# A change to a kernel

A Trainium2 kernel in Tile. Each change is traced through the code before it is run; then its result is given, and at the end why.

## The inputs

From the reference program:

~~~python
D_MODEL = 2048
BATCH = 1
SEQ = 512
DEPTH = 1
DEC_BATCH = 8
DEC_SEQ = 8
PAST_LEN = 2048
PAGE_SIZE = 128
N_HEADS = 16
HEAD_DIM = 64
KV_HEADS = 4
Q_PER_KV = N_HEADS // KV_HEADS
ATT_WIDTH = N_HEADS * HEAD_DIM
KV_WIDTH = KV_HEADS * HEAD_DIM
CMP_BLOCK = 32
SEL_BLOCK = 64
CMP_PER_SEL = SEL_BLOCK // CMP_BLOCK
N_SEL = 16
WINDOW = 512
Q_BLOCK = 128
SCALE = HEAD_DIM ** -0.5
D_RNN = 1024
RNN_BLOCKS = 16
RNN_BLOCK_DIM = D_RNN // RNN_BLOCKS
CONV_W = 4
LRU_C = 8.0
IN_SIZES = (ATT_WIDTH, 6 * KV_WIDTH, 3 * N_HEADS, ATT_WIDTH, D_RNN, D_RNN, D_MODEL, D_MODEL)
IN_COLS = 2 * ATT_WIDTH + 6 * KV_WIDTH + 3 * N_HEADS + 2 * D_RNN + 2 * D_MODEL
EPS = 1e-6
NEG = -1e30
TINY = 1e-30
kernel_name = 'nsa_rglru_gated_hybrid_step'
~~~

The reference program's inputs, by name, type and shape:

~~~text
x_prompt: float32 [1, 512, 2048]
x_sample: float32 [8, 8, 2048]
cache_cmp: float32 [1, 160, 128, 2, 4, 64]
cache_sel: float32 [1, 160, 128, 2, 4, 64]
cache_win: float32 [1, 8, 512, 2, 4, 64]
state_h: float32 [1, 8, 1024]
state_conv: float32 [1, 8, 3, 1024]
page_table: int32 [8, 16]
norm_g: float32 [1, 2048]
w_in: float32 [1, 2048, 9776]
q_norm_g: float32 [1, 64]
k_norm_g: float32 [1, 3, 64]
w_cmp: float32 [1, 32, 2, 64]
conv_w: float32 [1, 4, 1024]
conv_b: float32 [1, 1024]
w_rg: float32 [1, 16, 64, 64]
b_rg: float32 [1, 1024]
w_ig: float32 [1, 16, 64, 64]
b_ig: float32 [1, 1024]
lru_lambda: float32 [1, 1024]
w_att_out: float32 [1, 1024, 2048]
w_rnn_out: float32 [1, 1024, 2048]
w_out: float32 [1, 2048, 2048]
~~~

## The kernel

This version passes the check below. Parts that the changes do not touch are left out, as marked.

~~~python
from contextlib import ExitStack
import numpy as np
import concourse.bass as bass
import concourse.tile as tile
from concourse import mybir
from concourse.bass import ds
from concourse._compat import with_exitstack
F = mybir.dt.float32
R = mybir.dt.float32r
I32 = mybir.dt.int32
AF = mybir.ActivationFunctionType
OP = mybir.AluOpType
AX = mybir.AxisListType
VLAG = 4
KEPT = 3
# ... lines 16 to 26 stand in the diff
SEQ = 512
DB = 8
DT = 8
NT = 576
HF = 288
KG = 4
HD = 64
# ... lines 34 to 38 left out
EPS = 1e-6
CST = {}
def _constants():
    cols, at = [], 0
    def add(name, a):
# ... lines 44 to 46 left out
        cols.append(a)
# ... lines 48 to 54 left out
    add("halves", np.stack([p < 64, p >= 64], 1))
# ... lines 56 to 62 left out
    tt = p % 8
    s = np.arange(8)
    add("snew", np.where(s[None, :] > tt[:, None], NEG, 0.0))
# ... lines 66 to 73 left out
def column_tiles():
# ... lines 75 to 77 left out
    tiles = [(("gn",), off["gn"] + np.arange(48))]
# ... lines 79 to 87 left out
        for rp in range(2):
# ... lines 89 to 92 left out
        tiles.append((("rg", c), off["rg"] + c * 128 + np.arange(128)))
# ... lines 94 to 96 left out
def nsa_rglru_step(ctx, tc, a, o):
    nc = tc.nc
    T, V, A, G, S = nc.tensor, nc.vector, nc.scalar, nc.gpsimd, nc.sync
    PS = bass.MemoryType.PSUM
    ctx.enter_context(tc.manual_schedule())
    cp = ctx.enter_context(tc.tile_pool(name="cp", bufs=1))
    wp = ctx.enter_context(tc.tile_pool(name="wp", bufs=1))
    xp = ctx.enter_context(tc.tile_pool(name="xp", bufs=1))
    ep = ctx.enter_context(tc.tile_pool(name="ep", bufs=1))
# ... lines 106 to 109 left out
    def bank(tag):
        t = ps.tile([128, 512], F, tag=tag, name=tag, bufs=banks[tag])
        current[tag] = (current[tag] + [t])[-banks[tag]:]
        return t
# ... lines 114 to 117 left out
    cq = cqs.enter_context(tc.tile_pool(name="cq", bufs=1))
# ... lines 119 to 124 left out
        at, n = CST[name]
        return cst[:, at:at + n]
    def P(name, i=0):
        return par[:, PAR[name][0] + i:PAR[name][0] + i + 1]
    ident = C("ident")
    tg_d = {(w, j): dp.tile([128, NT], F, name=f"tg_{w}_{j}") for w in range(2) for j in range(16)}
    sg_d = {j: dp.tile([128, NT], F, name=f"sg_{j}") for j in range(8)}
    ot_d = {g: dp.tile([128, 2, 512], F, name=f"ot_{g}") for g in range(KG)}
    kc_d = {b: dp.tile([128, 4, 64], F, name=f"kc_{b}") for b in range(KEPT, DB)}
    m_d = {k: dp.tile([128, NT], F, name=f"m_{k}") for k in range(16)}
    gs_d = dp.tile([48, 64], F, name="gs_d")
    tiles = []
    for n, (kind, cols) in enumerate(column_tiles()):
        src = a["w_gn"] if kind[0] == "gn" else a["w_in"]
        units = [src[h] if kind[0] == "gn" else src[n - 1, h] for h in range(2)]
        tiles.append((kind, len(cols), units))
    AHEAD = 3
    for j in range(16 + AHEAD):
        if j < 16:
            tiles.append((("ur", j), 128, [a["w_rnn"][j]]))
        if j >= AHEAD:
            tiles.append((("ua", j - AHEAD), 128, [a["w_att"][j - AHEAD]]))
    for j in range(YSTD):
        tiles.append((("y", j), 128, [a["w_out"][j, 0], a["w_out"][j, 1]]))
    for j in range(YSTD, 16, 2):
        tiles.append((("Y", j), 128, [None] * 7))
    slots, wunits, unit_of = [], [], {}
    for n, (kind, m, units) in enumerate(tiles):
        base = len(slots)
        if n == 0:
            continue
        if kind[0] == "Y":
            for u in range(7):
                slots.append((n, 0, u))
                unit_of[n, u] = len(wunits)
                wunits.append((n, u, base - 2 + u))
            continue
        for h in range(2):
            for u in range(len(units)):
                slots.append((n, h, u))
        if n == 1:
# ... lines 166 to 171 stand in the diff
    WRAW, WHL = 2, 3
    raw, whl = {}, {}
    def w_load(k):
        if k >= len(wunits):
            return
        n, u, _ = wunits[k]
        if tiles[n][0][0] == "Y":
            return
        t = wp.tile([128, 8, 128], F, tag="raw", name="raw", bufs=WRAW)
        S.dma_start(t, tiles[n][2][u])
        raw[k] = t
    def w_high(k):
        n, u, _ = wunits[k]
        hi = wp.tile([128, 8, 128], R, tag="whi", name="whi", bufs=WHL)
        lo = wp.tile([128, 8, 128], R, tag="wlo", name="wlo", bufs=WHL)
        A.activation(hi, raw[k], AF.Copy)
        whl[n, u] = (hi, lo)
    def w_low(k):
        n, u, _ = wunits[k]
        hi, lo = whl[n, u]
        V.tensor_sub(lo, raw.pop(k), hi.bitcast(F))
# ... lines 193 to 201 stand in the diff
    warm = stp.tile([128, 1], F, name="warm")
    busy = stp.tile([128, 512], R, name="busy")
    V.memset(busy.bitcast(F), 0.0)
    G.memset(warm, 0.0)
    A.activation(warm, warm, AF.Square)
    idle = bank("t")
# ... lines 208 to 211 left out
    gn_raw, gnw = [], []
    for u in range(2):
        gn_raw.append(stp.tile([128, 8, 48], F, name=f"gnr{u}"))
        gnw.append(stp.tile([128, 8, 112], R, name=f"gnw{u}"))
        G.memset(gnw[u][:, :, 48:64].bitcast(F), 0.0)
# ... lines 217 to 222 stand in the diff
        if c == 0:
            S.dma_start(xs[c][:, 0], xin[c][:, 0])
            S.dma_start(gn_raw[0], tiles[0][2][0])
            S.dma_start(xs[c][:, 1], xin[c][:, 1])
        else:
            S.dma_start(xs[c], xin[c])
        if c in (1, 4):
            w_load(c == 4)
# ... lines 231 to 241 stand in the diff
            x = xs[c][:, b]
            xh[k] = xp.tile([128, NT], R, tag="xh", name="xh", bufs=16)
            xl[k] = xp.tile([128, NT], R, tag="xl", name="xl", bufs=16)
            A.activation(xh[k], x, AF.Copy, scale=P("ng", k))
            V.scalar_tensor_tensor(xl[k], x, P("ng", k), xh[k].bitcast(F), OP.mult, OP.subtract)
            if k in (0, 7):
                gn_split(k // 7)
            if k in (3, 9):
# ... lines 250 to 257 stand in the diff
    rstd = cp.tile([128, NT], F, name="rstd")
    e2 = cq.tile([128, NT], F, name="e2")
    e2t = cq.tile([128, 4], F, name="e2t")
    gq8 = cp.tile([128, 1], F, name="gq8")
    V.tensor_scalar_mul(gq8, P("gq"), 0.125)
    def x_mean(h):
        hs = slice(h * HF, h * HF + HF)
        b = bank("m")
        T.matmul(b[:, :HF], ones, xsum[:, hs], start=True, stop=True)
        V.tensor_scalar(rstd[:, hs], b[:, :HF], 1.0 / D, EPS, op0=OP.mult, op1=OP.add)
    def x_norm():
        V.tensor_scalar_mul(e2, rstd, EPS)
        b = bank("m")
        for i in range(4):
            T.matmul(b[:, 2 * i:2 * i + 2], xsum[:, i * 128:i * 128 + 128], ones[:, :2], start=True, stop=True)
        V.tensor_scalar(e2t, b[:, :8].rearrange("p (i two) -> p i two", two=2)[:, :, 0], EPS / D, EPS * EPS,
                        op0=OP.mult, op1=OP.add)
        A.activation(rstd, rstd, AF.Sqrt)
# ... lines 276 to 291 stand in the diff
    vn = ap.tile([128, 2, 2, 64], F, name="vn")
    osm = cp.tile([128, 8, 64], F, name="osm")
# ... lines 294 to 301 stand in the diff
    def evac(kind, h, b):
        hs = slice(h * HF, h * HF + HF)
        z = b[:, :HF]
        name = kind[0]
        if name == "Y":
            y_evac(kind[1], kind[2], z)
            return
        if name == "gn":
            if h == 0:
                held["gn"] = etile("gn")
            t = held["gn"]
            A.activation(t[:48, hs], b[:48, :HF], AF.Copy)
            V.tensor_add(t[:48, hs], t[:48, hs], b[64:112, :HF])
            if h == 1:
                def sigmoids():
                    V.tensor_mul(t[:48], t[:48], rstd[:48])
                    A.activation(t[:48], t[:48], AF.Tanh, scale=0.5)
                    V.tensor_scalar(t[:48], t[:48], 0.5, 0.5, op0=OP.mult, op1=OP.add)
                at(NORM + 2, sigmoids)
                def gates():
                    m = bank("m")
                    for i in range(4):
                        T.transpose(m[:, i * 48:i * 48 + 48], t[:48, i * 128:i * 128 + 128], ident[:48, :48])
                    V.tensor_copy(gT.rearrange("p i c -> p (i c)"), m[:, :192])
                at(NORM + 4, gates)
                def rows():
                    S.dma_start(gs_d, t[:48, 512:576])
                    for br in range(3):
                        S.dma_start(gR[:, br, :], gs_d[br * 16:br * 16 + 16, :].rearrange("g (t b) -> (g t) b", b=8))
                at(NORM + 4, rows)
# ... lines 332 to 343 stand in the diff
            if early:
                scaled = max(NORM + 3, now[0] + 1)
                at(scaled, lambda: V.tensor_mul(t, t, rstd))
                after = scaled + 1 - now[0]
            row = g if name == "c" else KG + g
            store(lambda: S.dma_start(o["kv"][row], t), after + 1)
            if name == "v":
                def vt():
                    for br in range(2):
                        V.tensor_copy(vn[(g % 2) * 64:(g % 2) * 64 + 64, g // 2, br, :], t[br * 64:br * 64 + 64, 512:576])
                    m = bank("t")
                    for k in range(4):
                        T.transpose(m[:, k * 128:k * 128 + 128], t[:, k * 128:k * 128 + 128], ident)
                    v = ap.tile([128, 4, 2, 2, 64], R, tag="v", name="v", bufs=VB)
                    src = m.rearrange("p (k br d) -> p k br d", k=4, br=2)
                    A.activation(v[:, :, :, 0, :], src, AF.Copy)
                    V.tensor_sub(v[:, :, :, 1, :], src, v[:, :, :, 0, :].bitcast(F))
                    VV[g] = v
                at(now[0] + after, vt)
            else:
                def comp():
                    pr = etile("pr")
                    G.tensor_tensor(pr[:, :512].rearrange("p (n j) -> p n j", j=32),
# ... lines 367 to 376 stand in the diff
                    at(now[0] + 1, total)
                at(now[0] + after, comp)
# ... lines 379 to 393 stand in the diff
            n0 = min(SEQ - h * HF, HF)
            if h == 0:
                for hl in range(2):
                    Q[g, rp * 2 + hl] = ap.tile([128, SEQ], R, tag="q", name="q", bufs=8)
                held["qsq"] = etile("qsq")
            sq = held["qsq"]
            ts = slice(h * HF, h * HF + n0)
            for hl in range(2):
                q = Q[g, rp * 2 + hl]
                me, other = slice(hl * 64, hl * 64 + 64), slice(64 - hl * 64, 128 - hl * 64)
                A.activation(q[me, ts], b[me, :n0], AF.Copy, scale=gq8[me])
                V.scalar_tensor_tensor(q[other, ts], b[me, :n0], gq8[me], q[me, ts].bitcast(F), OP.mult, OP.subtract)
            A.activation(sq[:, ts], b[:, :n0], AF.Square)
# ... lines 407 to 422 stand in the diff
        elif name == "gm":
            _, w, j = kind
# ... lines 425 to 442 stand in the diff
            c = kind[1]
            if h == 0:
                xr = rp_["p"].tile([128, 608], F, tag="xr", name="xr", bufs=2)
                held["xr"] = xr
                G.memset(xr[:, 0:3], 0.0)
# ... lines 448 to 466 stand in the diff
            j = kind[1]
            if h == 0:
                held["ur", j] = etile("ur")
            V.scalar_tensor_tensor(held["ur", j][:, hs], gates_in[1, j][:, hs], 1.0, z, OP.add, OP.mult)
        elif name == "ua":
            j = kind[1]
            t, m = gates_in[0, j], held["ur", j]
            V.scalar_tensor_tensor(t[:, hs], t[:, hs], 1.0, z, OP.add, OP.mult)
            G.tensor_tensor(m[:, hs], m[:, hs], t[:, hs], op=OP.add)
            if h == 0:
                mh[j] = xp.tile([128, NT], R, tag="xh", name="mh", bufs=16)
                ml[j] = xp.tile([128, NT], R, tag="xl", name="ml", bufs=16)
            if h == 1:
                S.dma_start(m_d[j], m)
            A.activation(mh[j][:, hs], m[:, hs], AF.Copy)
            V.tensor_sub(ml[j][:, hs], m[:, hs], mh[j][:, hs].bitcast(F))
        elif name == "y":
            j = kind[1]
            t = res_in[j][:, j % 2]
            V.scalar_tensor_tensor(t[:, hs], z, 0.25, t[:, hs], OP.mult, OP.add)
            if h == 1:
                store(lambda: S.dma_start(o["y"][j], t), 1)
    def norms(g):
        k, v, rq = held["k"], held["ksq"], held["rq"]
        cc, sq = held["cc"]
        m = bank("m")
        T.matmul(m[:, :16], C("bones"), sq, start=True, stop=True)
        V.tensor_scalar(sq, m[:, :16], 1.0 / HD, EPS, op0=OP.mult, op1=OP.add)
        A.activation(sq, sq, AF.Sqrt)
        A.activation(rq, rq, AF.Sqrt)
        A.activation(v, v, AF.Sqrt)
        m = bank("t")
        T.transpose(m[:16, :128], cc, ident)
        vc = VCB[g % 2]
        A.activation(vc[:16, 0, :], m[:16, 64:128], AF.Copy)
        V.tensor_sub(vc[:16, 1, :], m[:16, 64:128], vc[:16, 0, :].bitcast(F))
        VC[g] = vc
        def small():
            V.reciprocal(sq, sq)
            V.reciprocal(rq, rq)
            RQ[g] = rq
            kc2 = pp["p"].tile([128, 32], R, tag="kc2", name="kc2", bufs=2)
            kc = pp["p"].tile([128, 16], F, tag="kc", name="kc", bufs=2)
            lo = slice(0, 64)
            V.scalar_tensor_tensor(kc[lo], cc[lo], P("gk0")[lo], sq[lo], OP.mult, OP.mult)
            for hl in range(2):
                d = slice(hl * 64, hl * 64 + 64)
                A.activation(kc2[d, 0:16], kc[lo], AF.Copy)
            for hl in range(2):
                d = slice(hl * 64, hl * 64 + 64)
                V.tensor_sub(kc2[d, 16:32], kc[lo], kc2[lo, 0:16].bitcast(F))
            KC[g] = kc2
        def root(h):
            hs = slice(h * HF, h * HF + HF)
            V.reciprocal(v[:, hs], v[:, hs])
            V.scalar_tensor_tensor(k[:, hs], k[:, hs], P("gk12"), v[:, hs], OP.mult, OP.mult)
            if h == 1:
                store(lambda: S.dma_start(o["kv"][2 * KG + g], k))
# ... lines 525 to 532 stand in the diff
            V.tensor_sub(kl[me], k[me, :SEQ], kh[me].bitcast(F))
            V.tensor_sub(kl[other], k[me, :SEQ], kh[me].bitcast(F))
            K[g, br] = (kh, kl)
        for n, f in enumerate((small, lambda: root(0), lambda: root(1), lambda: split(0), lambda: split(1), lambda: ready.add(g))):
            if n in FULL:
                full.add(now[0] + 1 + n)
            at(now[0] + 1 + n, f)
# ... lines 540 to 549 stand in the diff
    pgroups = []
    for g in range(KG):
        for i in range(4):
            for br in range(3):
                x = Group()
# ... lines 555 to 557 left out
                x.P = {}
                pgroups.append(x)
    CE = {}
    def c_first(g):
        s = bank("s")
# ... lines 563 to 566 left out
        e = pp["p"].tile([128, 4, 4, 16], F, tag="ce", name="ce", bufs=1)
        sm = pp["p"].tile([128, 2, 4, 4], F, tag="csm", name="csm", bufs=2)
# ... lines 569 to 571 left out
        for i in range(4):
            V.tensor_tensor(e[:, i], s5[:, i, :, 0], vb[:, i, None, :].to_broadcast([128, 4, 16]), op=OP.add)
# ... lines 574 to 577 left out
        V.tensor_sub(e3, e3, m3[:, 0, :, None].to_broadcast([128, 16, 16]))
        V.tensor_mul(e3, e3, RQ[g].rearrange("p i r -> p (i r)")[:, :, None].to_broadcast([128, 16, 16]))
        A.activation(e3, e3, AF.Exp)
    def c_second(g):
# ... lines 582 to 584 left out
        for i in range(4):
            V.tensor_mul(e[:, i], e[:, i], vis[:, i, None, :].to_broadcast([128, 4, 16]))
# ... lines 587 to 589 left out
        V.tensor_mul(sm[:, 1], sm[:, 1], gT[:, :, g * 4:g * 4 + 4])
    def p_scores(x, part):
# ... lines 592 to 594 left out
        rq = RQ[g]
        if br == 0:
# ... lines 597 to 600 left out
            V.tensor_mul(pc[:, :, 0:16], e[:, i], sm[:, 1, i, :, None].to_broadcast([128, 4, 16]))
            return
        kh, kl = K[g, br - 1]
        z = C("z")[:, 384 - i * 128:512]
        sm = pp["p"].tile([128, 4, 2], F, tag="sm", name="sm", bufs=8)
        r0 = part * 2
        for r in (r0, r0 + 1):
# ... lines 608 to 614 stand in the diff
        for r in (r0, r0 + 1):
            p = x.P[r]
            A.activation(p[:, :n], p[:, :n], AF.Exp, bias=sm[:, 1, r - r0:r - r0 + 1], scale=rq[:, i, r:r + 1],
                         accum_out=sm[:, 2, r - r0:r - r0 + 1])
        def scale():
            V.reciprocal(sm[:, 3], sm[:, 2])
            V.tensor_mul(sm[:, 3], sm[:, 3], gT[:, i, br * 16 + g * 4 + r0:br * 16 + g * 4 + r0 + 2])
            for r in (r0, r0 + 1):
                p = x.P[r]
                G.tensor_scalar(p[:, :n], p[:, :n], sm[:, 3, r - r0:r - r0 + 1], 1.0, op0=OP.mult, op1=OP.mult)
        scales.append(scale)
    def p_turn(x, kt):
        t = bank("t")
# ... lines 628 to 634 stand in the diff
        x.T = getattr(x, "T", {})
        x.T[kt] = (hi, lo)
    obank, scales = {}, []
    def p_out(x, kt):
        g, i, br = x.g, x.i, x.br
        if br == 0:
            obank["p"] = bank("o")
        ob = obank["p"]
        hi, lo = x.T.pop(kt)
        v = VC[g].rearrange("p h d -> p (h d)") if br == 0 else VV[g][:, kt, br - 1].rearrange("p h d -> p (h d)")
        T.matmul(ob, v, hi, start=br == 0, stop=False)
        T.matmul(ob, v, lo, start=False, stop=br == 2 and kt == i)
        if br == 2 and kt == i:
            tmp = etile("ot")[:64, :512]
            A.activation(tmp, ob[64:128, :], AF.Copy)
            res = pp["p"].tile([128, 2, 128], F, tag="ores", name="ores", bufs=2)
            for par_ in range(2):
                def pick(t):
                    return t.rearrange("p (rp par q) -> p rp par q", rp=2, par=2)[:, :, par_, :]
                V.tensor_add(res[par_ * 64:par_ * 64 + 64], pick(ob[0:64, :]), pick(tmp[:, :]))
            store(lambda: S.dma_start(ot_d[g][:, :, i * 128:i * 128 + 128], res), 1)
    def prompt_steps():
        order = [0, 1] + [j for k in range(2, len(pgroups), 3) for j in ((k, k + 1) if k % 12 == 11 else (k + 1, k)) + (k + 2,) if j < len(pgroups)]
        scores = [(k, part) for k in order for part in range(pgroups[k].parts)]
        blocks = [(k, kt) for k, x in enumerate(pgroups) for kt in range(x.kts)]
        done_at, pend = {}, []
        ia = ic = step = 0
        while ic < len(blocks) or pend:
# ... lines 663 to 669 left out
            if ic < len(blocks) and len(pend) < 2:
                k, kt = blocks[ic]
                if done_at.get(k, step) < step - 1:
                    p_turn(pgroups[k], kt)
                    pend.append((step, pgroups[k], kt))
# ... lines 675 to 686 left out
            yield moved
    def live(k, cur):
        if cur >= len(pgroups):
            return True
        if pgroups[k].br:
# ... lines 692 to 705 stand in the diff
            V.reciprocal(sq[:, hs], sq[:, hs])
            V.scalar_tensor_tensor(z2[:, hs], z2[:, hs], gq8, sq[:, hs], OP.mult, OP.mult)
        for n, f in enumerate((mean, lambda: root(0), lambda: root(1))):
            at(now[0] + 1 + n, f)
    def q_batch(x):
        x.q = pp["s"].tile([128, 192], F, tag="qb", name="qb", bufs=1)
        G.memset(x.q, 0.0)
        for c in range(2):
            for gl in range(2):
                me = slice(gl * 64, gl * 64 + 64)
                off = c * 128 + gl * 32
                V.tensor_copy(x.q[me, off:off + 32].rearrange("p (r t) -> p r t", t=8), zs[me, c, :, x.b:64:8])
        x.qh = pp["s"].tile([128, 192], R, tag="qh", name="qh", bufs=2)
        x.ql = pp["s"].tile([128, 192], R, tag="ql", name="ql", bufs=2)
        A.activation(x.qh, x.q, AF.Copy)
# ... lines 721 to 723 left out
    batches = [Batch() for _ in range(DB)]
    for b, x in enumerate(batches):
        x.b = b
        x.P, x.T, x.V, x.K, x.cr = {}, {}, {}, {}, {}
    ids = {}
    def page(b, n, use):
        if n == 0:
            _, ids[use] = nc.values_load_multi_w_load_instructions(
# ... lines 732 to 734 left out
    def c_load(x, n):
        t = pp["p"].tile([128, 4, 128], F, tag="cr", name="cr", bufs=3)
        S.dma_start(t, a["cmp"][ds(page(x.b, n, "c"), 1)].rearrange("o p c f -> p (o c) f"))
        x.cr[n] = t
    def c_weigh(x, n):
        v = x.cr[n].rearrange("p c (n j) -> p c n j", j=32)
# ... lines 741 to 754 stand in the diff
        A.activation(x.sq, x.kvx[:, 0:2, 8:72], AF.Square)
        for c, new in ((0, kn), (2, vn)):
            for br in range(2):
                G.tensor_copy(x.kvx[:, c:c + 2, br * 72:br * 72 + 8], new[:, :, br, x.b:64:8])
    def c_norm(x):
        sq = x.sq
        m = bank("m")
        T.matmul(m[:, :128], C("bones"), sq.rearrange("p c n -> p (c n)"), start=True, stop=True)
        x.m = m
    def c_root(x):
        sq, m = x.sq, held_bank("m", x.m)
        V.tensor_scalar(sq.rearrange("p c n -> p (c n)"), m[:, :128], 1.0 / HD, EPS, op0=OP.mult, op1=OP.add)
        A.activation(sq, sq, AF.Sqrt)
    def c_keys(x):
        V.reciprocal(x.sq, x.sq)
        V.scalar_tensor_tensor(x.kvx[:, 0:2, 8:72], x.kvx[:, 0:2, 8:72], P("gk0"), x.sq, OP.mult, OP.mult)
# ... lines 771 to 773 left out
    def x_scores(x):
        m = bank("m")
        s_scores(m[:, :80], x, lambda c: x.kvx[:, c, :])
        x.m = m
    def x_exp(x):
        m = held_bank("m", x.m)
        x.e = pp["s"].tile([128, 80], F, tag="se", name="se", bufs=3)
        x.sm = pp["s"].tile([128, 24], F, tag="ssm", name="ssm", bufs=3)
# ... lines 782 to 791 left out
    def x_sum(x):
        m = bank("m")
        T.matmul(m[:, :64], C("rsum"), x.e[:, 8:72], start=True, stop=True)
        x.m = m
    def x_select(x):
# ... lines 797 to 806 left out
        x.bias = pp["s"].tile([128, 32], F, tag="sbias", name="sbias", bufs=2)
        V.tensor_scalar(x.bias, imp, -1.5, NEG, op0=OP.is_gt, op1=OP.mult)
# ... lines 809 to 827 left out
    def k_split(x, n):
        t = kraw.pop((x.b, n))
        kh = pp["s"].tile([128, 2, 256], R, tag="skh", name="skh", bufs=KB)
        kl = pp["s"].tile([128, 2, 256], R, tag="skl", name="skl", bufs=KB)
        A.activation(kh, t, AF.Copy)
        G.tensor_tensor(kl, t, kh.bitcast(F), op=OP.subtract)
        x.K[n] = kh, kl
    def k_scores(x, n):
        if n % 2 == 0:
            x.s = bank("s")
        kh, kl = x.K.pop(n)
        dst = x.s[:, n % 2 * 256:n % 2 * 256 + 256]
        for c in range(2):
            q = slice(c * 64, c * 64 + 128)
            T.matmul(dst, x.qh[:, q], kh[:, c, :], start=c == 0, stop=False)
            T.matmul(dst, x.ql[:, q], kh[:, c, :], start=False, stop=False)
            T.matmul(dst, x.qh[:, q], kl[:, c, :], start=False, stop=c == 1)
# ... lines 845 to 851 stand in the diff
                                   x.bias[:, n2 * 8:n2 * 8 + 8, None].to_broadcast([128, 8, 64]), 1.0, -3.0e38,
                                   OP.add, OP.max, sm[:, 4 + n2:5 + n2])
        else:
            V.tensor_tensor_reduce(p[:, :8], s[:, :8], C("wm"), 1.0, -3.0e38, OP.add, OP.max, sm[:, 9:10])
            V.tensor_tensor_reduce(p[:, 8:], s[:, 8:], C("zero").to_broadcast([128, 504]), 1.0, -3.0e38, OP.add, OP.max, sm[:, 11:12])
# ... lines 857 to 862 left out
    def s_exp(x, n2):
        sm, e = x.sm, x.e
        if n2 < 5:
            p = x.P[n2]
# ... lines 867 to 879 left out
    def p_scale(x, n2):
        G.tensor_scalar(x.P[n2], x.P[n2], x.sm[:, 23:24] if n2 == 4 else x.sm[:, 22:23], 1.0, op0=OP.mult, op1=OP.mult)
    def s_turn(x, n2):
        t = x.t = bank("t")
        if n2 < 5:
            for k in range(4):
                T.transpose(t[:, k * 128:k * 128 + 128], x.P[n2][:, k * 128:k * 128 + 128], ident)
        else:
            T.transpose(t[:80, 0:128], x.e, ident)
            for c in range(2):
# ... lines 890 to 896 stand in the diff
            A.activation(pt[:, :, :, 0, :], src, AF.Copy)
            V.tensor_sub(pt[:, :, :, 1, :], src, pt[:, :, :, 0, :].bitcast(F))
        else:
            src = t[:80, 0:128].rearrange("p (c q) -> p c q", c=2)
            A.activation(pt[:80, 0, :, 0, :], src, AF.Copy)
            V.tensor_sub(pt[:80, 0, :, 1, :], src, pt[:80, 0, :, 0, :].bitcast(F))
            v = ap.tile([128, 2, 2, 2, 128], R, tag="v", name="vx", bufs=VB)
            src = t[:80, 128:384].rearrange("p (c d) -> p c d", c=2)
            A.activation(v[:80, 0, :, 0, :], src, AF.Copy)
            V.tensor_sub(v[:80, 0, :, 1, :], src, v[:80, 0, :, 0, :].bitcast(F))
            x.V[-1] = ([v[:, 0]],)
# ... lines 908 to 914 stand in the diff
            v = ap.tile([128, 2, 2, 2, 128], R, tag="v", name="sv", bufs=VB)
            parts = [(v, src)]
            x.V[n] = ([v[:, u] for u in range(2)], parts)
        for v, src in parts:
            A.activation(v[:, :, :, 0, :], src, AF.Copy)
# ... lines 920 to 922 left out
    def s_out(x, n):
        if n < 0:
            x.o = bank("o")
        ob = held_bank("o", x.o)
        pt = x.T[n // 2 if n >= 0 else 5]
        v = x.V.pop(n)[0]
        rows = slice(0, 128) if n >= 0 else slice(0, 80)
        for u in range(2 if n >= 0 else 1):
            k = n % 2 * 2 + u if n >= 0 else 0
            for c in range(2):
                T.matmul(ob[:, c * 256:c * 256 + 256], pt[rows, k, c].rearrange("p h q -> p (h q)"),
                         v[u][rows, c].rearrange("p h d -> p (h d)"), start=n < 0 and c == 0,
                         stop=n == 9 and u == 1, skip_group_check=True)
    def s_sum(x):
        ob = held_bank("o", x.o)
        t1 = etile("t1")[:, :256].rearrange("p (c d) -> p c d", c=2)
        t2 = etile("t2")[:, :256].rearrange("p (c d) -> p c d", c=2)
        v = ob.rearrange("p (c h d) -> p c h d", c=2, h=2)
        A.activation(t1, v[:, :, 0, :], AF.Copy)
        V.tensor_add(t2, v[:, :, 1, :], t1)
        x.t2 = t2
    def s_fin(x):
        m = bank("m")
# ... lines 946 to 948 left out
    def s_put(x):
        m = held_bank("m", x.m)
        for gl in range(2):
            for pr in range(2):
                src = m[gl * 64:gl * 64 + 64, :128].rearrange("p (c gg rp par t) -> p c gg rp par t", c=2, gg=2, rp=2, par=2)[:, :, gl, :, pr, :]
# ... lines 954 to 1009 left out
        for t, _, _, f, args in ev:
# ... lines 1011 to 1049 left out
        V.tensor_tensor(y, lam, s, op=OP.max)
        A.activation(y, y, AF.Exp, scale=-1.0)
# ... lines 1052 to 1173 left out
        for t, pool, tag, to in ((e, "h", "hr", t13), (f, "p", "t42", t42)):
# ... lines 1175 to 1180 left out
        tag, bufs = ("ya", 2) if c and par_ else ("yr", 3)
# ... lines 1182 to 1212 left out
    def y_product(n, j, u):
# ... lines 1214 to 1217 left out
        wh, wl = whl[n, u]
# ... lines 1219 to 1224 left out
    def y_evac(j, u, z):
        r = res_in[j].rearrange("p c (h t) -> p (c h) t", h=2)
        to = {0: r[:, 1:], 1: r[:, 1:2], 2: r[:, 0:1], 3: r[:, 3:], 4: r[:, 1:], 5: r[:, 1::2], 6: r[:, 2:3]}[u]
# ... lines 1228 to 1238 left out
    slot_of = {0: 0}
# ... lines 1240 to 1245 left out
    evs = []
    gbs = {}
    HS = slice(0, HF), slice(HF, NT)
    def gn_products(c):
        for k in (2 * c, 2 * c + 1):
# ... lines 1251 to 1253 left out
            for h in range(2):
                if k == 0:
                    gbs["gn", h] = bank("s")
                T.matmul(gbs["gn", h][:112, :HF], w, xh[k][:, HS[h]], start=k == 0, stop=False, skip_group_check=True)
            for h in range(2):
                T.matmul(gbs["gn", h][:48, :HF], w[:, :48], xl[k][:, HS[h]], start=False, stop=k == 15, skip_group_check=True)
        if c == 7:
            for h in range(2):
                evs.append((tiles[0][0], h, gbs["gn", h]))
    def first_products(s):
# ... lines 1264 to 1267 left out
        for k in (2 * s, 2 * s + 1):
            wh, wl = whl[1, k // 8]
            for h in range(2):
                if k == 0:
                    gbs[h] = bank("g")
                T.matmul(gbs[h][:, :HF], wh[:, k % 8, :], xh[k][:, HS[h]], start=k == 0, stop=False)
                T.matmul(gbs[h][:, :HF], wl[:, k % 8, :], xh[k][:, HS[h]], start=False, stop=False)
                T.matmul(gbs[h][:, :HF], wh[:, k % 8, :], xl[k][:, HS[h]], start=False, stop=k == 15)
        if s == 7:
            for h in range(2):
                evs.append((tiles[1][0], h, gbs[h]))
    for n, t in enumerate(tiles):
        if t[0][0] == "Y":
            y_plan(n, t[0][1])
# ... lines 1282 to 1287 stand in the diff
            sample_n = next(ssteps, None)
    at(slot_of[last_q] + 20, q_sample)
    for b in range(DB):
        at(20 + 4 * b, lambda b=b: S.dma_start(o["wink"][b], a["wink"][b]))
        at(22 + 4 * b, lambda b=b: S.dma_start(o["winv"][b], a["winv"][b]))
    for s, (n, h, u) in enumerate(slots):
        now[0] = s
        kind, m, units = tiles[n]
        if s == slot_of[first_r]:
            for _ in psteps:
                pass
            for _ in ssteps:
# ... lines 1300 to 1303 left out
            att.close()
            cqs.close()
            rp_["h"] = ctx.enter_context(tc.tile_pool(name="hp", bufs=1))
            rp_["s"] = ExitStack()
            rp_["p"] = rp_["s"].enter_context(tc.tile_pool(name="rp", bufs=1))
            rnn_begin()
        if s == slot_of[first_u] - 9:
# ... lines 1311 to 1313 left out
            rp_["s"].close()
            rp_["s"] = ExitStack()
            rp_["p"] = rp_["s"].enter_context(tc.tile_pool(name="up", bufs=1))
            for ct in range(8):
                at(s + 3 * ct // 2, lambda ct=ct: oa_make(ct))
        if s == slot_of[first_y]:
            for e in evs:
                evac(*e)
            evs.clear()
            rp_["s"].close()
            rp_["p"] = ctx.enter_context(tc.tile_pool(name="yp", bufs=1))
        ws = []
        while wnext < len(wunits) and wunits[wnext][2] <= s:
            w_high(wnext)
            ws.append(wnext)
            wnext += 1
        for f in scales:
            f()
        scales.clear()
        for f in later.pop(s, []):
# ... lines 1334 to 1339 stand in the diff
            x_norm()
        if s < slot_of[first_r]:
            if not prompt_done:
                prompt_done = next(psteps, None) is None and s >= sample_from
                if s >= PG and s not in full:
                    at(s, lambda: next(pages, None), True)
                if prompt_done:
                    sample_from = s + 1
                    ssteps = sample_steps()
                    for _ in pages:
                        pass
                    pp["stack"].close()
                    pp["s"] = att.enter_context(tc.tile_pool(name="sp", bufs=1))
            else:
                sample_work(s + 0.5)
        if kind[0] == "Y":
            for e in evs:
                evac(*e)
            evs.clear()
# ... lines 1359 to 1362 left out
        for n2 in range(n, len(tiles)):
            if slot_of[n2] > s + 3:
                break
            name, j = tiles[n2][0][0], tiles[n2][0][-1]
            if name in ("ua", "ur") and "p" in rp_ and s >= slot_of[first_u] - 9 and (name == "ur", j) not in gates_in:
                t = gates_in[name == "ur", j] = rp_["p"].tile([128, NT], F, tag="tgi", name="tgi", bufs=4)
                S.dma_start(t, tg_d[int(name == "ur"), j])
            if name in ("y", "Y") and j not in res_in and s >= slot_of[first_y]:
                j -= j % 2
                res_in[j] = res_in[j + 1] = rp_["p"].tile([128, 2, NT], F, tag="res", name="res", bufs=2)
                S.dma_start(res_in[j], xin[j // 2])
        for e in evs:
            evac(*e)
        evs = []
        for f in behind.pop(s, []):
# ... lines 1378 to 1383 stand in the diff
            continue
        wh, wl = whl[n, u]
        last = u == len(units) - 1
        for step, (h2, k) in enumerate([(h, k) for k in range(8)]):
            kk = u * 8 + k
            name = kind[0]
            if kk == 0:
                gbs[h2] = bank("g")
            gb = gbs[h2]
            hs = slice(h2 * HF, h2 * HF + HF)
            if step == 4 and ssteps is not None and s < slot_of[first_r]:
# ... lines 1395 to 1401 left out
            else:
                r_h, r_l = xh[kk], xl[kk]
            T.matmul(gb[:, :HF], wh[:, k, :], r_h[:, hs], start=kk == 0, stop=False)
            T.matmul(gb[:, :HF], wh[:, k, :], r_l[:, hs], start=False, stop=False)
            T.matmul(gb[:, :HF], wl[:, k, :], r_h[:, hs], start=False, stop=last and k == 7)
            if last and k == 7:
                evs.append((kind, h2, gb))
    now[0] = len(slots)
    for e in evs:
# ... lines 1411 to 1414 left out
_OUT = {
    "y": (16, 128, NT), "kv": (12, 128, NT), "wink": (8, 128, 2, 512), "winv": (8, 128, 4, 256),
    "h": (128, 8, 9), "cv": (128, 8, 9, 3),
}
def _layout(x):
# ... lines 1420 to 1423 left out
    tiles = column_tiles()
# ... lines 1425 to 1459 left out
def _results(q):
# ... lines 1461 to 1478 left out
    cc = np.ascontiguousarray
# ... lines 1480 to 1492 left out
~~~

## The check

Each version is built for the chip and then run in the instruction-level simulator with its race detector on. The run must end, and the outputs must be finite and agree with the reference within bounds. A version can fail by a data race, a semaphore race, a deadlock, NaN or inf, wrong values, a read of memory that it has not written, or a refusal by the build. The simulator fills memory that was never written with NaN and refuses most reads of bytes that still belong to an earlier tile. Tile gives a tile its slot at its first write; tiles of one tag take their slots in the order in which the code first writes them, while other ready work may be reordered; a deadlock over slots is found when the kernel is built.

## Change 1, to the kernel above

~~~diff
--- before.py
+++ after.py
@@ -16,11 +16,12 @@
 NORM = 15
 BASE = 2.0
 SQS = 4
+TURN = 5
 WARM = 9
 KEEP = 5, 3, 3, 2, 1
 KB, KS, KO = 2, 2, 0
 FULL = (0, 1)
-CF, PG = 18, 22
+CF, PG = 18, 25
 YSTD = 4
 SCH = 22, 38, 66, 5
 D = 2048
@@ -166,6 +167,8 @@
             slots += [(n, 1, u) for u in (0, 1, 0, 1)]
             wunits += [(n, 0, -2), (n, 1, -1)]
             continue
+        if n == TURN:
+            slots[base:] = [(n, h, u) for u in range(2) for h in range(2)]
         for u in range(len(units)):
             at = base - 2 if len(units) == 1 else (base - 3 if u == 0 else base - 1)
             wunits.append((n, u, at))
@@ -193,9 +196,13 @@
     def w_split(k):
         w_high(k)
         w_low(k)
+    def etile(name):
+        return ep.tile([128, NT], F, tag="e", name=name, bufs=5)
     xin = a["xT"]
     xh, xl = {}, {}
     S.dma_start(par, a["par"])
+    att = ExitStack()
+    ap = att.enter_context(tc.tile_pool(name="ap", bufs=1))
     st = ExitStack()
     stp = st.enter_context(tc.tile_pool(name="stp", bufs=1))
     xsum = stp.tile([128, NT], F, name="xsum")
@@ -217,6 +224,9 @@
     def gn_split(u):
         A.activation(gnw[u][:, :, :48], gn_raw[u], AF.Copy)
         V.tensor_sub(gnw[u][:, :, 64:], gn_raw[u], gnw[u][:, :, :48].bitcast(F))
+    ones = stp.tile([128, 128], F, name="ones")
+    G.memset(ones, 1.0)
+    sqs = [stp.tile([128, NT], F, tag="sq", name="sq", bufs=5) for _ in range(5)]
     xs = {}
     for c in range(8):
         xs[c] = stp.tile([128, 2, NT], F, name="xs", tag="xs", bufs=8)
@@ -231,11 +241,22 @@
         if c == 3:
             S.dma_start(gn_raw[1], tiles[0][2][1])
     def square(c):
-        A.activation(xs[c], xs[c], AF.Square)
-        if c:
-            V.tensor_add(xs[0], xs[0], xs[c])
-        if c == 7:
-            V.tensor_add(xsum, xs[0][:, 0], xs[0][:, 1])
+        for b in range(2):
+            if c + b == 0:
+                A.activation(xsum, xs[0][:, 0], AF.Square)
+                continue
+            sq = sqs[(2 * c + b) % 5]
+            A.activation(sq, xs[c][:, b], AF.Square)
+            V.tensor_add(xsum, xsum, sq)
+    def x_scale(k):
+        x = xs[k // 2][:, k % 2]
+        V.scalar_tensor_tensor(x, x, P("ng", k), rstd, OP.mult, OP.mult)
+    def x_turn(k):
+        x = xs[k // 2][:, k % 2]
+        xh[k] = xp.tile([128, NT], R, tag="xh", name="xh", bufs=16)
+        xl[k] = xp.tile([128, NT], R, tag="xl", name="xl", bufs=16)
+        A.activation(xh[k], x, AF.Copy)
+        V.tensor_sub(xl[k], x, xh[k].bitcast(F))
     for c in range(8):
         for b in range(2):
             k = 2 * c + b
@@ -250,8 +271,6 @@
                 w_split(k // 9)
                 w_load(2 + k // 9)
     S.dma_start(cst, a["const"])
-    ones = stp.tile([128, 128], F, name="ones")
-    G.memset(ones, 1.0)
     S.dma_start(pt_sb, a["page_table"])
     S.dma_start(wcs, a["wcs"])
     S.dma_start(wcp, a["wcp"])
@@ -276,16 +295,12 @@
         for h in range(2):
             hs = slice(h * HF, h * HF + HF)
             at(NORM + h, lambda hs=hs: V.reciprocal(rstd[:, hs], rstd[:, hs]), True)
-    att = ExitStack()
-    st.close()
-    ap = att.enter_context(tc.tile_pool(name="ap", bufs=1))
     pp = {"stack": ExitStack()}
-    pp["p"] = pp["stack"].enter_context(tc.tile_pool(name="pp", bufs=1))
     later, behind = {}, {}
     def at(slot, fn, last=False):
         (behind if last else later).setdefault(slot, []).append(fn)
     now = [0]
-    gT = pp["p"].tile([128, 4, 48], F, name="gT")
+    gT = ap.tile([128, 4, 48], F, name="gT")
     gR = ap.tile([128, 3, DB], F, name="gR")
     zs = ap.tile([128, 2, 4, 64], F, name="zs")
     kn = ap.tile([128, 2, 2, 64], F, name="kn")
@@ -294,8 +309,6 @@
     VB = 2
     K, Q, VV, KC, VC, RQ = {}, {}, {}, {}, {}, {}
     zk = {}
-    def etile(name):
-        return ep.tile([128, NT], F, tag="e", name=name, bufs=5)
     def store(fn, delay=2):
         at(now[0] + delay, fn)
     held = {}
@@ -332,12 +345,9 @@
         elif name in ("c", "v"):
             g = kind[1]
             if h == 0:
-                held[name] = etile(name), now[0] < NORM + 3
+                held[name] = etile(name), g == 0
             t, early = held[name]
-            if early:
-                A.activation(t[:, hs], z, AF.Copy)
-            else:
-                V.tensor_mul(t[:, hs], z, rstd[:, hs])
+            A.activation(t[:, hs], z, AF.Copy)
             if h == 0:
                 return
             after = 1
@@ -367,10 +377,10 @@
                                     t[:, :512].rearrange("p (n j) -> p n j", j=32),
                                     wcp[:, None, :].to_broadcast([128, 16, 32]), op=OP.mult)
                     def total():
-                        cc = pp["p"].tile([128, 16], F, tag="cc", name="cc", bufs=2)
+                        cc = ap.tile([128, 16], F, tag="cc", name="cc", bufs=2)
                         V.tensor_reduce(cc, pr[:, :512].rearrange("p (n j) -> p n j", j=32), axis=AX.X, op=OP.add)
                         def square():
-                            sq = pp["p"].tile([128, 16], F, tag="sq16", name="sq16", bufs=2)
+                            sq = ap.tile([128, 16], F, tag="sq16", name="sq16", bufs=2)
                             A.activation(sq, cc, AF.Square)
                             held["cc"] = (cc, sq)
                         at(now[0] + 1, square)
@@ -379,15 +389,18 @@
         elif name == "k":
             g = kind[1]
             if h == 0:
-                held["k"] = pp["p"].tile([128, NT], F, tag="kt", name="kt", bufs=1)
-                held["ksq"] = pp["p"].tile([128, NT], F, tag="ksq", name="ksq", bufs=1)
+                held["k"] = ap.tile([128, NT], F, tag="kt", name="kt", bufs=1)
+                held["ksq"] = ap.tile([128, NT], F, tag="ksq", name="ksq", bufs=1)
             t, sq = held["k"], held["ksq"]
             A.activation(t[:, hs], z, AF.Copy)
             A.activation(sq[:, hs], z, AF.Square)
             def ms():
                 m = bank("m")
                 T.matmul(m[:, :HF], C("bones"), sq[:, hs], start=True, stop=True)
-                V.scalar_tensor_tensor(sq[:, hs], m[:, :HF], 1.0 / HD, e2[:, hs], OP.mult, OP.add)
+                if g == 0:
+                    V.scalar_tensor_tensor(sq[:, hs], m[:, :HF], 1.0 / HD, e2[:, hs], OP.mult, OP.add)
+                else:
+                    V.tensor_scalar(sq[:, hs], m[:, :HF], 1.0 / HD, EPS, op0=OP.mult, op1=OP.add)
             at(now[0] + 2, ms)
         elif name == "q":
             g, rp = kind[1], kind[2]
@@ -407,16 +420,23 @@
             if h == 1:
                 gl = g % 2
                 for hl in range(2):
-                    A.activation(zs[gl * 64:gl * 64 + 64, g // 2, rp * 2 + hl, :], b[hl * 64:hl * 64 + 64, n0:HF], AF.Copy)
+                    to, zq = zs[gl * 64:gl * 64 + 64, g // 2, rp * 2 + hl, :], b[hl * 64:hl * 64 + 64, n0:HF]
+                    if g == 0:
+                        V.tensor_mul(to, zq, rstd[hl * 64:hl * 64 + 64, SEQ:])
+                    else:
+                        A.activation(to, zq, AF.Copy)
                 def msq():
                     if rp == 0:
-                        held["rq"] = pp["p"].tile([128, 4, 4], F, tag="rq", name="rq", bufs=2)
+                        held["rq"] = ap.tile([128, 4, 4], F, tag="rq", name="rq", bufs=2)
                     rq = held["rq"]
                     m = bank("m")
                     for i in range(4):
                         T.matmul(m[:, 2 * i:2 * i + 2], sq[:, i * 128:i * 128 + 128], C("halves"), start=True, stop=True)
-                    V.scalar_tensor_tensor(rq[:, :, rp * 2:rp * 2 + 2], m[:, :8].rearrange("p (i r) -> p i r", r=2), 1.0 / HD,
-                                           e2t[:, :, None].to_broadcast([128, 4, 2]), OP.mult, OP.add)
+                    q2, m2 = rq[:, :, rp * 2:rp * 2 + 2], m[:, :8].rearrange("p (i r) -> p i r", r=2)
+                    if g == 0:
+                        V.scalar_tensor_tensor(q2, m2, 1.0 / HD, e2t[:, :, None].to_broadcast([128, 4, 2]), OP.mult, OP.add)
+                    else:
+                        V.tensor_scalar(q2, m2, 1.0 / HD, EPS, op0=OP.mult, op1=OP.add)
                     if rp == 1:
                         at(now[0] + 2, lambda: norms(g))
                 at(now[0] + 2, msq)
@@ -425,18 +445,16 @@
             if h == 0:
                 held["gm"] = etile("gm")
             t = held["gm"]
-            V.tensor_mul(t[:, hs], z, rstd[:, hs])
-            A.activation(t[:, hs], t[:, hs], AF.Tanh, scale=0.5)
+            A.activation(t[:, hs], z, AF.Tanh, scale=0.5)
             if h == 1:
                 store(lambda: S.dma_start(tg_d[w, j], t))
         elif name == "ga":
             j = kind[1]
             if h == 0:
-                held["ga"] = (etile("ga"), etile("gat"))
-            t, tt = held["ga"]
-            V.tensor_mul(t[:, hs], z, rstd[:, hs])
-            A.activation(tt[:, hs], t[:, hs], AF.Tanh, scale=0.5)
-            V.scalar_tensor_tensor(t[:, hs], tt[:, hs], 1.0, t[:, hs], OP.add, OP.mult)
+                held["ga"] = etile("ga")
+            t = held["ga"]
+            A.activation(t[:, hs], z, AF.Tanh, scale=0.5)
+            V.scalar_tensor_tensor(t[:, hs], t[:, hs], 1.0, z, OP.add, OP.mult)
             if h == 1:
                 store(lambda: S.dma_start(sg_d[j], t))
         elif name == "rx":
@@ -448,19 +466,18 @@
                 G.tensor_copy(xr[:, 515:603].rearrange("p (b s) -> p b s", s=11)[:, :, 0:3], scv[:, c])
             xr = held["xr"]
             n0 = min(SEQ - h * HF, HF)
-            V.tensor_mul(xr[:, 3 + h * HF:3 + h * HF + n0], b[:, :n0], rstd[:, h * HF:h * HF + n0])
+            A.activation(xr[:, 3 + h * HF:3 + h * HF + n0], b[:, :n0], AF.Copy)
             if h == 1:
-                V.tensor_mul(xr[:, 515:603].rearrange("p (b s) -> p b s", s=11)[:, :, 3:11],
-                             b[:, n0:HF].rearrange("p (t b) -> p b t", b=8), rstd[:, SEQ:].rearrange("p (t b) -> p b t", b=8))
+                A.activation(xr[:, 515:603].rearrange("p (b s) -> p b s", s=11)[:, :, 3:11],
+                             b[:, n0:HF].rearrange("p (t b) -> p b t", b=8), AF.Copy)
                 rnn_chunk(c, xr)
         elif name == "rg":
             c = kind[1]
             if h == 0:
-                held["rg"] = (etile("rg"), etile("rgt"))
-            t, tt = held["rg"]
-            V.tensor_mul(t[:, hs], z, rstd[:, hs])
-            A.activation(tt[:, hs], t[:, hs], AF.Tanh, scale=0.5)
-            V.scalar_tensor_tensor(t[:, hs], tt[:, hs], 1.0, t[:, hs], OP.add, OP.mult)
+                held["rg"] = etile("rg")
+            t = held["rg"]
+            A.activation(t[:, hs], z, AF.Tanh, scale=0.5)
+            V.scalar_tensor_tensor(t[:, hs], t[:, hs], 1.0, z, OP.add, OP.mult)
             if h == 1:
                 rnn_out(c, t)
         elif name == "ur":
@@ -525,8 +542,8 @@
         def split(br):
             me = slice(br * 64, br * 64 + 64)
             V.tensor_copy(kn[(g % 2) * 64:(g % 2) * 64 + 64, g // 2, br, :], k[me, 512:576])
-            kh = ap.tile([128, SEQ], R, tag="k", name="kh", bufs=4)
-            kl = ap.tile([128, SEQ], R, tag="k", name="kl", bufs=4)
+            kh = pp["a"].tile([128, SEQ], R, tag="k", name="kh", bufs=4)
+            kl = pp["a"].tile([128, SEQ], R, tag="k", name="kl", bufs=4)
             other = slice(64 - br * 64, 128 - br * 64)
             A.activation(kh[me], k[me, :SEQ], AF.Copy)
             A.activation(kh[other], k[me, :SEQ], AF.Copy)
@@ -540,10 +557,10 @@
     ready, full = set(), set()
     VCB = []
     for i in range(2):
-        vc = pp["p"].tile([128, 2, 64], R, name=f"vc{i}")
+        vc = ap.tile([128, 2, 64], R, name=f"vc{i}")
         G.memset(vc.bitcast(F), 0.0)
         VCB.append(vc)
-    pc = pp["p"].tile([128, 4, 128], F, name="pc")
+    pc = ap.tile([128, 4, 128], F, name="pc")
     G.memset(pc, 0.0)
     class Group:
         pass
@@ -608,7 +625,7 @@
             s = bank("s")
             T.matmul(s[:, :n], Q[g, r][:, qs], kh[:, :n], start=True, stop=False)
             T.matmul(s[:, :n], Q[g, r][:, qs], kl[:, :n], start=False, stop=True)
-            p = ap.tile([128, 512], F, tag="p", name="p", bufs=6)
+            p = pp["a"].tile([128, 512], F, tag="p", name="p", bufs=6)
             x.P[r] = p
             V.tensor_tensor_reduce(p[:, :n], s[:, :n], z, 1.0, -3.0e38, OP.add, OP.max, sm[:, 0, r - r0:r - r0 + 1])
         V.scalar_tensor_tensor(sm[:, 1], sm[:, 0], -1.0, rq[:, i, r0:r0 + 2], OP.mult, OP.mult)
@@ -628,7 +645,7 @@
         for r in range(4):
             src = pc[:, r, :] if x.br == 0 else x.P[r][:, kt * 128:kt * 128 + 128]
             T.transpose(t[:, r * 128:r * 128 + 128], src, ident)
-        pt = ap.tile([128, 2, 512], R, tag="pt", name="pt", bufs=3)
+        pt = pp["a"].tile([128, 2, 512], R, tag="pt", name="pt", bufs=3)
         hi, lo = pt[:, 0], pt[:, 1]
         A.activation(hi, t, AF.Copy)
         V.tensor_sub(lo, t, hi.bitcast(F))
@@ -692,14 +709,13 @@
             return sum(len(pgroups[j].P) for j in range(cur, k + 1)) <= 4
         return cur > k - 3
     def q_sample():
-        sq = pp["p"].tile([128, NT], F, tag="ksq", name="qsq", bufs=1)[:, :512]
+        sq = ap.tile([128, NT], F, tag="ksq", name="qsq", bufs=1)[:, :512]
         z2 = zs.rearrange("p c r t -> p (c r t)")
         A.activation(sq, z2, AF.Square)
         def mean():
             m = bank("m")
             T.matmul(m, C("bones"), sq, start=True, stop=True)
-            V.scalar_tensor_tensor(sq.rearrange("p (x t) -> p x t", t=64), m.rearrange("p (x t) -> p x t", t=64), 1.0 / HD,
-                                   e2[:, None, SEQ:].to_broadcast([128, 8, 64]), OP.mult, OP.add)
+            V.tensor_scalar(sq, m, 1.0 / HD, EPS, op0=OP.mult, op1=OP.add)
             A.activation(sq, sq, AF.Sqrt)
         def root(h):
             hs = slice(h * 256, h * 256 + 256)
@@ -741,14 +757,14 @@
         G.tensor_tensor(v, v, wcs[:, :, None, :].to_broadcast([128, 4, 4, 32]), op=OP.mult)
     def c_reduce(x, n):
         if n == 0:
-            x.kvx = ap.tile([128, 4, 80], F, tag="skvx", name="skvx", bufs=3)
+            x.kvx = pp["a"].tile([128, 4, 80], F, tag="skvx", name="skvx", bufs=3)
         v = x.cr.pop(n).rearrange("p c (n j) -> p c n j", j=32)
         V.tensor_reduce(x.kvx[:, :, 8 + n * 4:12 + n * 4], v, axis=AX.X, op=OP.add)
         if n == 15 and x.b >= KEPT:
             S.dma_start(kc_d[x.b], x.kvx[:, :, 8:72])
     def c_fetch(x):
         if x.b >= KEPT:
-            x.kvx = ap.tile([128, 4, 80], F, tag="skvx", name="skvx", bufs=3)
+            x.kvx = pp["a"].tile([128, 4, 80], F, tag="skvx", name="skvx", bufs=3)
             S.dma_start(x.kvx[:, :, 8:72], kc_d[x.b])
     def c_square(x):
         x.sq = pp["s"].tile([128, 2, 64], F, tag="ssq", name="ssq", bufs=2)
@@ -845,7 +861,7 @@
     def k_max(x, n2):
         s, sm = held_bank("s", x.s), x.sm
         p = pp["s"].tile([128, 512], F, tag="p2", name="sp", bufs=2) if (x.b * 5 + n2) % 8 > 5 else \
-            ap.tile([128, 512], F, tag="p", name="sp", bufs=6)
+            pp["a"].tile([128, 512], F, tag="p", name="sp", bufs=6)
         x.P[n2] = p
         if n2 < 4:
             V.tensor_tensor_reduce(p.rearrange("p (n k) -> p n k", k=64), s.rearrange("p (n k) -> p n k", k=64),
@@ -890,7 +906,7 @@
                 T.transpose(t[:80, 128 + c * 128:256 + c * 128], x.kvx[:, 2 + c, :], ident)
     def s_turned(x, n2):
         t = held_bank("t", x.t)
-        pt = ap.tile([128, 4, 2, 2, 64], R, tag="pt", name="spt", bufs=3)
+        pt = pp["a"].tile([128, 4, 2, 2, 64], R, tag="pt", name="spt", bufs=3)
         x.T[n2] = pt
         if n2 < 5:
             src = t.rearrange("p (k c q) -> p k c q", k=4, c=2)
@@ -908,7 +924,7 @@
     def v_split(x, n):
         src = vraw.pop((x.b, n)).rearrange("p k (c d) -> p k c d", c=2)
         if n % 2:
-            v = [ap.tile([128, 1, 2, 2, 128], R, tag="k", name="sv1", bufs=4) for _ in range(2)]
+            v = [pp["a"].tile([128, 1, 2, 2, 128], R, tag="k", name="sv1", bufs=4) for _ in range(2)]
             parts = [(v[u], src[:, u:u + 1]) for u in range(2)]
             x.V[n] = ([v[u][:, 0] for u in range(2)], parts)
         else:
@@ -1282,6 +1298,18 @@
     for i in range(8):
         at(slot_of[first_y] + 3 * i // 2, lambda i=i: y_fetch(i))
         at(slot_of[first_y] + 2 + 3 * i // 2, lambda i=i: y_factors(i), True)
+    def turn_products(q):
+        for k in range(4 * q, 4 * q + 4):
+            wh, wl = whl[TURN, k // 8]
+            for h in range(2):
+                if k == 0:
+                    gbs[h] = bank("gs"[h])
+                T.matmul(gbs[h][:, :HF], wh[:, k % 8, :], xh[k][:, HS[h]], start=k == 0, stop=False)
+                T.matmul(gbs[h][:, :HF], wl[:, k % 8, :], xh[k][:, HS[h]], start=False, stop=False)
+                T.matmul(gbs[h][:, :HF], wh[:, k % 8, :], xl[k][:, HS[h]], start=False, stop=k == 15)
+        if q == 3:
+            for h in range(2):
+                evs.append((tiles[TURN][0], h, gbs[h]))
     def sample_work(s):
         nonlocal sample_n
         while sample_n is not None and sample_n < (s + 0.5 - sample_from) / (sample_to - sample_from):
@@ -1334,6 +1362,16 @@
             f()
         if SQS <= s < SQS + 8:
             at(s, lambda c=s - SQS: square(c), True)
+        if s == slot_of[TURN] + 5:
+            st.close()
+            pp["a"] = att.enter_context(tc.tile_pool(name="lp", bufs=1))
+            pp["p"] = pp["stack"].enter_context(tc.tile_pool(name="pp", bufs=1))
+        if NORM + 1 <= s < NORM + 5:
+            for k in range(4):
+                at(s, lambda k=4 * (s - NORM - 1) + k: x_scale(k), True)
+        if s > slot_of[TURN] and s <= slot_of[TURN] + 4:
+            for k in range(4):
+                x_turn(4 * (s - slot_of[TURN] - 1) + k)
         if NORM - 2 <= s < NORM:
             x_mean(s - NORM + 2)
         if s == NORM:
@@ -1378,6 +1416,9 @@
             f()
         if n == 1:
             first_products(s)
+            continue
+        if n == TURN:
+            turn_products(s - slot_of[n])
             continue
         if kind[0] == "Y":
             y_product(n, kind[1], u)
~~~

### Trace

1. The hunks in order.
 - Constants: `TURN = 5`, and `PG` goes from 22 to 25.
 - Slots: tile 5 runs u-major.
 - `etile` and pool `ap` move ahead of `stp`.
 - `ones` moves up; five `sq` tiles join `stp`.
 - `square` keeps `xs`; `x_scale` and `x_turn` are added, the latter on tags `xh` and `xl`.
 - The early `st.close()` and the early `pp["p"]` go. `gT`, `cc`, `sq16`, `kt`, `ksq`, `rq`, `vc`, `pc` move to `ap`; `k`, `p`, `pt`, `skvx` move to `pp["a"]`.
 - `evac`: `rstd` factors stay only for g == 0; the gate tiles read PSUM directly.
 - `q_sample` uses plain EPS; `turn_products` uses banks "g" and "s".
 - The main loop closes `st` at `slot_of[TURN] + 5` and calls the new functions.

2. Slot numbers. Tile 1 has 4 + 4 slots (0 to 7), tile 2 has 8-11, tile 3 has 12-15, tile 4 has 16-19, tile 5 has 20-23. `st.close()` is at slot 25. The g = 0 kinds c, v, k, q, q agree with `g == 0` if they are tiles 1 to 5; the full order is left out, but two q tiles per group and `TURN = 5` fit it.

3. Does tile 5 mix raw and normalised x? `turn_products(s - slot_of[n])` uses k 0..3 at slot 20, 4..7 at 21, 12..15 at 23. `x_turn(4 * (s - slot_of[TURN] - 1) + k)` replaces 0..3 at 21, before that slot's products, then 4..7 at 22 and 12..15 at 24. Each index is replaced one slot after its use, so tile 5 is raw throughout. Tile 6 starts at 24, after `x_turn` 12..15. Closed.

4. Is `rstd` final when `x_scale` reads it? `x_norm` runs at 15 and registers the reciprocals behind slots 15 and 16. `x_scale` is registered behind 16 during slot 16, after the reciprocal in that list. `xs` still holds x, because `square` now writes `xsum` or `sq`. The 16 scalings end behind slot 19, ahead of slot 21. Closed.

5. `xsum`: the first trip (c=0, b=0) writes it by activation; trips 1 to 15 add `sqs[1]`, `sqs[2]`, ..., `sqs[0]`. The last is behind slot 11 and `x_mean` reads at 13. `ones` is written before the loop. Closed.

6. Slots of `xh`, 16 buffers: the new `xh[0]` needs the old one freed. Its last reader is the slot 20 matmul, earlier on the PE, which does not depend on the new tile. The sequence repeats 0 to 15, so no cycle arises here.

7. Banks: `"gs"[h]` gives g and s. Tile 4's last bank is evacuated at slot 20 ahead of the products. Prompt scores need g = 0 ready, which comes after `norms` at 28. Tile 5's two halves are evacuated at 24 in order h = 0, h = 1, so `held["qsq"]` is set first.

8. Arithmetic. For g = 0, k uses `e2` and q uses `e2t`, the raw scaling; `zs` is multiplied by `rstd[..., SEQ:]`, 64 columns against `b[..., 224:288]`. One input is PSUM and one SBUF, which VectorE allows. For g ≥ 1 plain EPS is right. `ga` becomes (tanh(z/2) + 1) * z, one PSUM input. `q_sample` now sees normalised `zs`. Values close.

9. Names: `pp["p"]` and `pp["a"]` exist from slot 25. `small` for g = 0 falls at 29, `split` at 32, pages from `PG` = 25 in the behind list. `gT` is in `ap` and written at 19. Pool order is `ap`, `stp` closed, `lp`, `pp`, so closing stays nested.

10. Space is the remaining question: `stp` formerly closed before `ap` opened, so the two shared bytes. Now both are open through slot 24. Per partition, tag by tag:
 - `stp`: `xs` 8 * 4608 = 36864; `sq` 5 * 2304 = 11520; `xsum` 2304; `ones` 512; `busy` 2048; `gn_raw` 3072; `gnw` 7168; together 63488 plus `warm`.
 - `ap`: `gT` 768, `gR` 96, `zs` 2048, `kn` and `vn` 2048, `kt` and `ksq` 4608, `q` 8 * 2048 = 16384, `v` 2 * 4096 = 8192, `cc`, `sq16`, `rq` 384, `vc` 1024, `pc` 2048; together 37600.
 - `xp`: 2 * 16 * 2304 = 73728. `ep`: 5 * 2304 = 11520. `wp`: (2 + 3 + 3) * 4096 = 32768.
 The sum is 219104.

11. Other buffers opened earlier: `rstd` 2304, `osm` 2048, `e2` 2304. In `cst`, `ident`, `bones` and `rsum` take 512 each, and `z` 2048, since `C("z")[:, 384 - i * 128:512]` at i = 3 spans 512 columns. That adds 10240 and makes 229344, before `warm`, `gq8`, `e2t`, `par`, `wcs` (512), `wcp` (128) and the other constants. The Trainium skill's SBUF page gives 224 KiB active, 229376 bytes, and about 208 KiB (212992) after descriptor scratch. `wcs` alone passes 229376.

12. Does the old version exceed the same figure? There `ap` held 65376 and `pp` about 18944; with `xp`, `ep`, `wp` (118016) and the 10240 above this is about 212576 plus small tables. That sits close to the 208 KiB mark and far below 224 KiB; the sample phase cannot be totalled because `sp` is partly left out. So the passing version does not contradict a limit of 224 KiB, and the new early phase is roughly 17 KB larger than the old prompt phase.

13. Could lazy slots save it? By slot 24 only four of eight `q` buffers and one `v` buffer are written, leaving 12288 bytes untouched. If the allocator placed individual slots as they are first written, the live bytes would come to about 219 KB and could fit. A pool has `bufs` slots per tag, and splitting late tags into `lp` only matters if pools keep regions of their own. Which way the builder places them is not settled by the printed code.

14. Weighing. Data flow, order and arithmetic closed in steps 3 to 9; the riskiest new access is `x_turn`, closed by the one-slot lag. The one open fault is the coexistence of `stp` with `ap`: the reserved buffers exceed even the physical partition. The forecast is a refusal by the build for lack of SBUF space, tempered by the possibility of slot-wise placement.

Verdict before the run: the build refuses it (chance of passing: 42 in 100).

### Result

The version was refused by the build.

~~~text
ValueError: Not enough space for pool "stp" with 62.03125 kb per partition, max_allocated=0 in MemoryType.SB. There was 58.5 kb per partition left
  Pool allocated at kernel.py:207
  line 1531, in kernel: nsa_rglru_step(tc, a, o)
~~~

## Trying a fix

Step 10 found this fault. Its 63488 bytes for `stp`, plus 32 for `warm`, are the message's 62.03125 kb; beside `ap` only 58.5 kb remain. The repair must free 3616 bytes; two `sq` buffers give 4608 and leave the raw `xs` alone.

~~~diff
--- before.py
+++ after.py
@@ -227,5 +227,5 @@
     ones = stp.tile([128, 128], F, name="ones")
     G.memset(ones, 1.0)
-    sqs = [stp.tile([128, NT], F, tag="sq", name="sq", bufs=5) for _ in range(5)]
+    sqs = [stp.tile([128, NT], F, tag="sq", name="sq", bufs=3) for _ in range(3)]
     xs = {}
     for c in range(8):
@@ -246,5 +246,5 @@
                 A.activation(xsum, xs[0][:, 0], AF.Square)
                 continue
-            sq = sqs[(2 * c + b) % 5]
+            sq = sqs[(2 * c + b) % 3]
             A.activation(sq, xs[c][:, b], AF.Square)
             V.tensor_add(xsum, xsum, sq)
~~~

`stp` shrinks to 57.53125 kb against 58.5 kb. Three scratch tiles suffice: each square waits for the addition that last read its tile, and no addition needs a later square. The open risk is the sample phase: 8832 bytes moved from `pp` into `ap` now stay beside `lp` and `sp`, leaving 23296 bytes for `sp`. Its printed tiles take about 18656, but lines 809 to 827 are left out. A pass is more likely than not. Chance of passing: 70 in 100.

The patched version passed the check.

The run confirms that `stp` now fits and that the later phases passed with the moved tiles; the patched version was not run on a chip. The patch cures the fault for the check. It gives up two scratch tiles, so squares may run at most three tiles ahead. "each square waits" is too wide: trips 0 to 3 reuse no `sq` tile. Four `sq` tiles with `pc` moved to `pp` would free 4352 bytes, untested; `pp` opens only at slot 25, so the creation of `pc` and its `G.memset(pc, 0.0)` would have to move there too.

## Why change 1 failed

The deciding rule comes from the message: a pool needs its whole size free when it is opened, whether or not its buffers, or those of the pools beside it, have been written yet. Before the change, `st.close()` stood ahead of the opening of `ap`, so the two pools could share bytes, and `square` worked in place in `xs`, without scratch tiles of its own.

On a chip. The build refuses this version, so no program exists and nothing reaches a chip.

The trace in hindsight. The forecast of a refusal was right, and steps 10 and 11 decided it: 229344 plus `wcs` at 512 is 229856, above 229376. Step 1 overstates one thing: the `gn` tile, which has no group, also keeps its `rstd` factor in `sigmoids`, though the forecast does not rest on this. Step 13 left open whether slots are placed singly as first written; the refusal of a whole pool settles that doubt. Step 11 also cites the skill page's 208 KiB, or 212992, but `ap`, `xp`, `ep` and `wp` sum to 155616, and with 59904 left that is 215520, so the build's budget here is larger than the page's usable figure. Step 2's order of tiles 1 to 5 rested on left-out lines. The patched version passed, which agrees with the closing of data flow and order in steps 3 to 9.

To carry over. When a change opens one pool before another that used to be closed first, add the full reserved size of both, every tag times its `bufs`, to all pools open at that moment; buffers written only later still count.
